# A change to a kernel

A Trainium2 kernel in Tile. Each change is traced through the code before it is run; then its result is given, and at the end why.

## The inputs

From the reference program:

~~~python
D_MODEL = 1024
BATCH = 1
SEQ = 256
DEPTH = 2
GRID_W = 64
MEM_LEN = 256
HEAD_DIM = 64
Q_BLOCK = 128
ROPE_THETA = 10000.0
LN_EPS = 1e-5
RMS_EPS = 1e-6
NA_HEADS = 4
NA_ROWS = 8
NA_COLS = 16
GQA_HEADS = 8
GQA_KV_HEADS = 2
GQA_GROUP = GQA_HEADS // GQA_KV_HEADS
MLA_HEADS = 4
MLA_Q_RANK = 256
MLA_KV_RANK = 128
MLA_NOPE = 64
MLA_ROPE = 32
MLA_V = 64
N_BRANCH = 3
A_WIDTH = NA_HEADS * HEAD_DIM
B_WIDTH = GQA_HEADS * HEAD_DIM
C_WIDTH = MLA_HEADS * MLA_V
IN_SPLITS = (A_WIDTH, A_WIDTH, A_WIDTH,
             B_WIDTH, GQA_KV_HEADS * HEAD_DIM, GQA_KV_HEADS * HEAD_DIM,
             MLA_Q_RANK, MLA_KV_RANK, MLA_ROPE,
             N_BRANCH * D_MODEL)
IN_COLS = sum(IN_SPLITS)
MEM_HEADS = 4
MEM_HEAD_DIM = D_MODEL // MEM_HEADS
D_FF = ((8 * D_MODEL // 3 + 127) // 128) * 128
N_EXPERTS = 8
TOP_K = 2
N_DENSE = (DEPTH + 1) // 2
N_MOE = DEPTH // 2
ALPHA = (2 * DEPTH) ** 0.25
BETA = (8 * DEPTH) ** -0.25
ATT_HEADS = D_MODEL // HEAD_DIM
MAX_REACH = 2048
def setup_inputs(seed=0):
    out = dict(first_inputs(seed))
    for name, value in second_inputs(seed + 1).items():
        if name != "x":
            out[name + "_2"] = value
    return out
def setup_inputs(seed=0):
    import zlib
    import numpy as np
    out = dict(_drawn_inputs(seed))
    spreads = {}
    factors = {'na_rpb': 2.83,
     'gqa_q_norm': 8.0,
     'gqa_k_norm': 8.0,
     'mla_q_norm': 4.377,
     'mla_kv_norm': 3.814,
     'ssm_a_re_2': 200.0,
     'ssm_glu_b_2': 8.0,
     'ssm_a_im_2': 30.76,
     'ssm_log_dt_2': 34.648,
     'ssm_b_re_2': 42.792,
     'ssm_b_im_2': 42.856,
     'ssm_c_re_2': 43.44,
     'ssm_c_im_2': 42.568}
    for name, (base, spread) in spreads.items():
        noise = np.random.default_rng([zlib.crc32(name.encode()), seed]).standard_normal(out[name].shape)
        drawn = base * np.exp(spread * noise) if base else spread * noise
        out[name] = jnp.asarray(drawn.astype(out[name].dtype))
    for name, factor in factors.items():
        out[name] = (out[name] * factor).astype(out[name].dtype)
    return out
~~~

## The kernel

This version passes the check below. Parts that the changes do not touch are left out, as marked.

~~~python
import math
from contextlib import ExitStack, contextmanager, nullcontext
import numpy as np
import concourse.bass as bass
import concourse.tile as tile
from concourse import mybir
from concourse.bass import ds, ts
F32 = mybir.dt.float32
F32R = mybir.dt.float32r
I32 = mybir.dt.int32
BF16 = mybir.dt.bfloat16
AF = mybir.ActivationFunctionType
ALU = mybir.AluOpType
AX = mybir.AxisListType
PSUM = bass.MemoryType.PSUM
P = 128
T = 256
D = 1024
DEPTH = 2
ALPHA = (2 * DEPTH) ** 0.25
LN_EPS = 1e-5
RMS_EPS = 1e-6
D_FF = 2816
NE = 8
NEG = -1e30
RAW, WHL, LNF = 6, 4, 2
QB = "naqk"
MSHARE, ESHARE = 0, 3
OSHARE = 0
PGA = False
# ... lines 31 to 44 stand in the diff
GXW = 1
GSAT = (4, 5)
SP = (4, 4, 4, 6)
SSMAT = (1, 2, 3, 4, 5, 6, 7)
SSMC = (1, 4)
XR, RR = 4, 2
ER, EX, EL, EY = 3, 1, 5, 24
EARLY = ([(0, i) for i in range(4, 9)] + [(ER, i) for i in range(5)] + [(EL, 0), (EL, 1)],
         [(EX, 16), (EX, 17), (0, EY)])
def AFF(nc):
    return nc.gpsimd
def ROTE(nc):
    return nc.vector
def SSE(nc):
    return nc.gpsimd
def NRM(nc):
    return nc.vector
HT = 128
C_LNG, C_LNB = 0, 56
C_MQ, C_MKV = 112, 116
C_PRE = 118
C_PSC = 134
C_D, C_GB = 150, 154
C_N = 158
class Cat:
    def __init__(self, *xs):
        self.at = [(x, k) for x in xs for k in range(x[0].shape[1])]
    def __getitem__(self, i):
        return _CatPart(self, i)
class _CatPart:
    def __init__(self, cat, i):
        self.cat, self.i = cat, i
    def __getitem__(self, key):
        x, k = self.cat.at[key[1]]
        return x[self.i][(key[0], k) + tuple(key[2:])]
class Net:
    def __init__(self, ctx, tc, I):
        self.tc, self.nc, self.I = tc, tc.nc, I
        nc = self.nc
        E = ctx.enter_context
        self.const = E(tc.tile_pool(name="const", bufs=1))
        self.rawpool, self.rawat = E(tc.tile_pool(name="raw", bufs=RAW)), dict(tag="raw")
        self.wh = E(tc.tile_pool(name="wh", bufs=WHL))
        self.wl = E(tc.tile_pool(name="wl", bufs=WHL))
        self.keep = E(tc.tile_pool(name="keep", bufs=1))
        self.act = None
        self.sm = E(tc.tile_pool(name="sm", bufs=2))
        self.pm = E(tc.tile_pool(name="pm", bufs=3, space=PSUM))
        self.pt = E(tc.tile_pool(name="pt", bufs=2, space=PSUM))
        self.ready = {}
        self.turn = self.share = self.spare = 0
        self.after = None
        self.step = None
        self.ring, self.ringat = None, -1
        self.cst = {}
        for n in ("ident", "pp"):
            t = self.const.tile(list(I[n].shape), F32, name=n)
            nc.sync.dma_start(t, I[n])
            self.cst[n] = t
        self.ident = self.cst["ident"]
        self.pp = self.cst["pp"]
    @contextmanager
    def phase(self, name):
        with self.tc.tile_pool(name=name, bufs=1, reuse_waits="tile") as p:
            old, self.act = self.act, p
            yield p
            self.act = old
    def mmps(self, name="ps", tag="ps"):
        return self.pm.tile([P, 512], F32, tag=tag, name=name, bufs={"ps": 3, "sc": 2, "pv": 1}[tag])
    def tps(self, name="tp"):
        return self.pt.tile([P, 512], F32, tag="tp", name=name)
    def bcast(self, row, n, tag, bufs=1):
        t = self.keep.tile([P, n], F32, tag=tag, name=tag, bufs=bufs)
        self.rowload(t, row)
        return t
    def rsqrt(self, out, var, n, eps, scale=1.0):
# ... lines 121 to 123 left out
        v.tensor_scalar(ve, var, scale, eps, op0=ALU.mult, op1=ALU.add)
# ... lines 125 to 134 left out
    def fetch(self, src, name="w"):
        k, n = src.shape
        raw = None
# ... lines 138 to 140 left out
        if raw is None:
# ... lines 142 to 146 left out
    def wtile(self, src, name="w"):
# ... lines 148 to 150 left out
        raw = self.ready.pop((src.tensor.name, src.offset), None)
        if raw is None:
# ... lines 153 to 155 left out
        after = None
# ... lines 157 to 159 left out
        queue = self.tc.issue_after(after.ins) if after else nullcontext()
        H = self.wh.tile([P, kb, n], F32R, tag="wh", name=f"{name}_h")
        L = self.wl.tile([P, kb, n], F32R, tag="wl", name=f"{name}_l")
# ... lines 163 to 172 left out
    def split(self, src, H, L, scale=None):
        nc = self.nc
        if scale is None:
            ins = nc.scalar.copy(H, src)
            nc.vector.tensor_tensor(L, src, H.bitcast(F32), op=ALU.subtract)
        else:
            ins = nc.scalar.activation(H, src, AF.Copy, scale=scale)
            nc.vector.scalar_tensor_tensor(L, src, scale, H.bitcast(F32), op0=ALU.mult, op1=ALU.subtract)
        return ins
    def mm3(self, ps, sH, sL, mH, mL, first, last, skip=False):
        mm = self.nc.tensor.matmul
        mm(ps, sH, mH, start=first, stop=False, skip_group_check=skip)
        mm(ps, sL, mH, start=False, stop=False, skip_group_check=skip)
        mm(ps, sH, mL, start=False, stop=last, skip_group_check=skip)
    def xT(self, kb, tag, bufs=1):
# ... lines 188 to 190 left out
        H = pool.tile([P, kb, T], F32R, tag=tag + "h", name=tag + "h", bufs=bufs)
        L = pool.tile([P, kb, T], F32R, tag=tag + "l", name=tag + "l", bufs=bufs)
        return H, L
    def lin_tok(self, x, w, c0, n, evac, name="w", tag="ps", lag=False):
# ... lines 195 to 197 left out
        ps = [self.mmps(tag=tag) for _ in range(2)]
# ... lines 199 to 204 left out
        for a in steps:
            H, L = self.wtile(w[a * P:min(kb, a + 2) * P, c0:c0 + n], name)
            go(0, a, H, L)
            if a in tail:
                late.append((1, a, H, L))
# ... lines 210 to 226 left out
    def feat_mm(self, x, w, c0, outs, name="w", bank=False):
        n = len(outs) - 1
        kb = w.shape[0] // P
        for a in range(0, kb, 4):
            b = min(kb, a + 4)
            H, L = self.wtile(w[a * P:b * P, c0:c0 + P * len(outs)], name)
# ... lines 233 to 236 left out
    def transpose_to(self, src, x, k0, half, nblk, gcol=None, bcol=None, scale=None):
        nc = self.nc
        xH, xL = x
        for a in range(0, nblk, 4):
# ... lines 241 to 247 left out
            if gcol is None:
                self.split(src3, hh, ll, scale)
            elif bcol is None:
                for k in range(a, b):
                    self.evacuated = self.split(src3[:, k - a], hh[:, k - a], ll[:, k - a], gcol[:, k:k + 1])
            else:
                f = self.sm.tile([P, 4, P], F32, tag="lnf", name="lnf", bufs=LNF)
                for k in range(a, b):
                    g, o = gcol[:, k:k + 1], bcol[:, k:k + 1]
                    if k - a < 3:
                        self.evacuated = nc.scalar.activation(f[:, k - a], src3[:, k - a], AF.Identity, scale=g,
                                                              bias=o)
# ... lines 260 to 266 left out
    def ln_stats(self, r, st=None):
# ... lines 268 to 271 left out
        if st is None:
# ... lines 273 to 278 left out
    def ln_scale(self, r, rs, nb):
        self.nc.scalar.activation(r[:, :512], r[:, :512], AF.Identity, scale=rs, bias=nb)
        self.nc.vector.tensor_scalar(r[:, 512:], r[:, 512:], rs, nb, op0=ALU.mult, op1=ALU.add)
    def layer_norm(self, r, idx, half, x):
        _, rs, nb = self.ln_stats(r)
        self.ln_scale(r, rs, nb)
        self.transpose_to(r, x, 0, half, 8, self.pp[:, C_LNG + 8 * idx:], self.pp[:, C_LNB + 8 * idx:])
    def affine(self, rs, idx, hs):
        v = self.nc.vector
        for c in range(2):
            sl = ts(c, 512)
            g = self.bcast(self.I["lng"][idx, sl], 512, "lngt")
            b = self.bcast(self.I["lnb"][idx, sl], 512, "lnbt")
            for r, h in zip(rs, hs):
                AFF(self.nc).tensor_tensor(h[:, sl], r[:, sl], g, op=ALU.mult)
                AFF(self.nc).tensor_tensor(h[:, sl], h[:, sl], b, op=ALU.add)
    def rowload(self, t, row):
        src = bass.AP(tensor=row.tensor, offset=row.offset, ap=[[0, P], [1, t.shape[-1]]])
        self.nc.sync.dma_start(t, src)
    def rtile(self):
        return self.keep.tile([P, D], F32, tag="rt", name="rt", bufs=2)
# ... lines 300 to 323 left out
    def residual(self, x, w, idx):
        r = self.residual_sum(x, w)
        xo = self.xT(8, "x")
        for t in range(2):
            self.layer_norm(r[t], idx, t, xo)
        self.affine(r, idx, self.h)
        return xo
    def att_scores(self, q, k):
        ps = self.mmps("sc", "sc")
# ... lines 333 to 337 left out
    def att_probs(self, ps, scale, bias=None, pr=None):
        nc, v = self.nc, self.nc.vector
        if pr is None:
# ... lines 341 to 345 left out
        if bias is not None:
            for i in range(2):
                v.tensor_tensor_reduce(pr[:, i], src[:, i], bias[:, i], scale, -3e38, op0=ALU.add, op1=ALU.max,
                                       accum_out=mx[:, i:i + 1])
            src, scale = pr, 1.0
        else:
            v.tensor_reduce(mx, src, axis=AX.X, op=ALU.max)
        v.tensor_scalar(ng, mx, -scale, None, op0=ALU.mult)
        for i in range(2):
            nc.scalar.activation(pr[:, i], src[:, i], AF.Exp, scale=scale, bias=ng[:, i:i + 1],
# ... lines 356 to 360 left out
    def att_pT(self, pr, parts=None):
# ... lines 362 to 367 left out
        if parts:
            pT = [self.act.tile([P, 2, T], F32R, tag=n, name=n, bufs=4) for n in parts]
            self.split(tp, *pT)
# ... lines 371 to 375 left out
        ps = self.mmps("pv", "pv")
# ... lines 377 to 399 left out
    def hybrid(self, x, l):
        nc, v, act = self.nc, self.nc.vector, self.act
        I = self.I
# ... lines 403 to 423 left out
        for t in range(2):
# ... lines 425 to 428 left out
            nc.scalar.activation(sq, cz[:, :256], AF.Square, scale=1.0 / 16, accum_out=ss[:, 0:1])
            nc.scalar.activation(sq[:, :128], cz[:, 256:], AF.Square, scale=128 ** -0.5, accum_out=ss[:, 1:2])
# ... lines 431 to 433 left out
            self.transpose_to(cz, cx, 0, t, 2, gcol=self.pp[:, C_MQ + 2 * l:])
            self.transpose_to(cz[:, 256:], cx, 2, t, 1, gcol=self.pp[:, C_MKV + l:])
# ... lines 436 to 454 left out
            self.rope(kr, kr, cosc[:, t], sinc[:, t], 16, tmp[:, :, 4:])
            v.tensor_copy(kc[t][:, :, 64:], kr.to_broadcast([P, 4, 32]))
            for src, dst in ((qc[t], qcT), (kc[t], kcT)):
                tp = self.tps()
                for h in range(4):
                    nc.tensor.transpose(tp[:96, ts(h, P)], src[:, h], self.ident)
                nc.scalar.copy(dst[:, :, ts(t, P)], tp[:96].rearrange("p (b q) -> p b q", q=P))
        self.lin_tok(x, w, 512, 512, ev(0, 512), name="wb")
        self.lin_tok(x, w, 1024, 512, ev(512, 512), name="wb")
        yT = self.xT(8, "x")
        def attend(pairs, y0, scale, bias=None):
            def finish(b, hs, pTs):
                o = self.att_pv([vv for _, _, vv in hs], pTs)
                self.split(o, yT[0][:, y0 + b], yT[1][:, y0 + b])
            for b, hs in enumerate(pairs):
                pTs = []
                for i, (q, k, _) in enumerate(hs):
                    pr = None
                    if bias is not None:
                        pr = act.tile([P, 2, T], F32, tag="pr", name="nab", bufs=4)
                        nc.sync.dma_start(pr, bias[2 * b + i].rearrange("(t q) k -> q t k", q=P))
                    pTs.append(self.att_pT(self.att_probs(self.att_scores([q], [k]), scale, pr, pr)))
                finish(b, hs, pTs)
        def hv(f, h):
            return [f[t][:, h * 64:h * 64 + 64] for t in range(2)]
        za = [z[t][:, 0:256] for t in range(2)]
        zv = [z[t][:, 896:1024] for t in range(2)]
        na = [[(qkT[64 * i:64 * i + 64, b], qkT[64 * i:64 * i + 64, 2 + b], hv(za, 2 * b + i)) for i in range(2)]
              for b in range(2)]
        attend(na, 0, 1.0, I["nab"][l])
        qb = act.tile([P, 4, T], F32, tag=QB, name="qb")
        kb = act.tile([P, T], F32, tag="kb", name="kb")
        for t in range(2):
            qk = z[t][:, 256:896].rearrange("p (h d) -> p h d", d=64)
            sq = act.tile([P, 10, 64], F32, tag="scrA", name="gsq")
            ss = self.sm.tile([P, 10], F32, tag="gss", name="gss")
            rr = self.sm.tile([P, 10], F32, tag="grr", name="grr")
            nc.scalar.activation(sq, qk, AF.Square)
            v.tensor_reduce(ss, sq, axis=AX.X, op=ALU.add)
            self.rsqrt(rr, ss, 10, RMS_EPS, 1.0 / 64)
            v.tensor_tensor(sq, qk, rr.unsqueeze(2).to_broadcast([P, 10, 64]), op=ALU.mult)
            v.tensor_tensor(sq[:, :8], sq[:, :8], gn[:, 0:1].to_broadcast([P, 8, 64]), op=ALU.mult)
            v.tensor_tensor(sq[:, 8:], sq[:, 8:], gn[:, 1:2].to_broadcast([P, 2, 64]), op=ALU.mult)
            qr = qk
            tmp = act.tile([P, 2, 10, 32], F32, tag="scrC", name="gtmp")
            self.rope(qr, sq, cosb[:, t], sinb[:, t], 32, tmp)
            tp = self.tps()
            for b in range(4):
                nc.tensor.transpose(tp[:, ts(b, P)], qr[:, 2 * b:2 * b + 2, :].rearrange("p h d -> p (h d)"), self.ident)
            nc.scalar.copy(qb[:, :, ts(t, P)], tp.rearrange("p (b q) -> p b q", q=P))
            tp = self.tps()
            nc.tensor.transpose(tp[:, :P], qr[:, 8:10, :].rearrange("p h d -> p (h d)"), self.ident)
            nc.scalar.copy(kb[:, ts(t, P)], tp[:, :P])
        def gq(h):
            r = slice(64 * (h // 4), 64 * (h // 4) + 64)
            return (qb[r, h % 4], kb[r], hv(zv, h // 4))
        ml = [[(qcT[:, 2 * b + i], kcT[:, 2 * b + i], [vc[t][:, 2 * b + i] for t in range(2)]) for i in range(2)]
              for b in range(2)]
        attend(ml, 6, 96 ** -0.5)
        attend([[gq(2 * b), gq(2 * b + 1)] for b in range(4)], 2, 0.125)
        gt, mg, mx = {}, [], []
        def gates(br, c):
            for t in range(2):
                gt[br, c, t] = act.tile([P, 512], F32, tag=f"gt{t}", name=f"gt{t}", bufs=3)
            self.lin_tok(x, w, 1952 + 1024 * br + 512 * c, 512,
                         lambda t, ps: nc.scalar.activation(gt[br, c, t], ps, AF.Tanh, scale=0.5), name="wg")
        def project(br, nm, k0, kn, c):
            def ev_p(t, ps):
                g, m = gt[br, c, t], mg[t][:, ts(c, 512)]
# ... lines 524 to 531 stand in the diff
        def more(n):
            for _ in range(n):
                if todo:
                    gates(*todo.pop(0))
        more(3)
        mg.extend((self.rtile(), self.rtile()))
        for br in BRO:
            nm, k0, kn = branches[br]
            if br == BRO[2]:
                mx = self.xT(8, "x")
            for c in range(2):
                project(br, nm, k0, kn, c)
                if br == BRO[2]:
                    for t in range(2):
                        self.transpose_to(mg[t][:, ts(c, 512)], mx, 4 * c, t, 4, scale=0.5)
                more(1)
        return mx
    def mem_x(self, tag):
        x = self.xT(8, tag)
        self.mem = self.act
        m = self.act.tile([P, 2, D], F32, tag="mraw", name="mraw")
        self.nc.sync.dma_start(m, self.I["mem"].rearrange("(t p) c -> p t c", p=P))
        for t in range(2):
            self.transpose_to(m[:, t], x, 0, t, 8)
        return x
    def memory_k(self, l, memx, part):
        if part == 0:
            self.km = [self.kvp.tile([P, 8, T], F32R, tag="km" + q, name="km" + q) for q in "hl"]
        k = self.km
        self.lin_feat(memx, self.I["mem_wkv"][l], 256 * part, 256,
                      lambda b, ps: self.split(ps, *(a[:, 2 * part + b] for a in k)), name="wmk")
    def memory_v(self, l, memx, c0, n):
        if c0 == 0:
            self.vm = [self.act.tile([P, 2, D], F32R, tag="vm" + q, name="vm" + q) for q in "hl"]
        vm = self.vm
        self.lin_tok(memx, self.I["mem_wkv"][l], D + c0, n,
                     lambda t, ps: self.split(ps, *(a[:, t, c0:c0 + n] for a in vm)), name="wmv")
    def fill(self, memx, l, items, spare=0):
        self.spare = spare
        for i in items:
            if isinstance(i, tuple):
                self.memory_v(l, memx, *i)
            else:
                self.memory_k(l, memx, i)
        self.spare = 0
    def memory_attention(self, x, l, memx):
        nc, act = self.nc, self.act
        I = self.I
        self.fill(memx, l, FILL[l][0], SP[0])
        q = [self.mem.tile([P, 8, T], F32R, tag="mraw", name="qmh"), act.tile([P, 8, T], F32R, tag="qml", name="qml")]
        self.lin_feat(x, I["mem_wq"][l], 0, D, lambda b, ps: self.split(ps, q[0][:, b], q[1][:, b]), name="wmq")
        yT = self.xT(8, "x")
        pTs = []
        for h in range(4):
            ps = self.mmps("sc", "sc")
            for t in range(2):
                for j in range(2):
                    b = 2 * h + j
                    self.mm3(ps[:, ts(t, T)], q[0][:, b, ts(t, P)], q[1][:, b, ts(t, P)], self.km[0][:, b],
                             self.km[1][:, b], j == 0, j == 1)
            pTs.append(self.att_pT(self.att_probs(ps, 1.0 / 16), ("pTh", "pTl")))
        self.fill(memx, l, FILL[l][1])
        for h in range(4):
            ps = self.mmps("pv", "pv")
            for j in range(2):
                for kb in range(2):
                    vs = [a[:, kb, h * 256 + j * P:h * 256 + j * P + P] for a in self.vm]
                    self.mm3(ps[:, ts(j, T)], *vs, pTs[h][0][:, kb], pTs[h][1][:, kb], kb == 0, kb == 1)
            self.split(ps.rearrange("p (j q) -> p j q", q=T), yT[0][:, 2 * h:2 * h + 2], yT[1][:, 2 * h:2 * h + 2])
        return yT
    def ffn(self, x, l):
# ... lines 603 to 605 left out
        for c in range(11):
# ... lines 607 to 609 left out
            for j, ps in enumerate(pss):
# ... lines 611 to 613 left out
                self.split(s, hid[0][:, 2 * c + j], hid[1][:, 2 * c + j])
        return self.residual(hid, self.I["ffn_w_down"][0], 3 + 3 * l)
    def moe_setup(self, idx):
# ... lines 617 to 623 left out
            v.tensor_copy(self.cst[n + "16"], self.cst[n])
        rr = act.tile([P, 8, NE], F32, tag="rtr", name="rtr")
        nc.sync.dma_start(rr, self.I["moe_router"][0].rearrange("(k p) e -> p k e", p=P))
        self.rgb = act.tile([P, 8, 2, NE], F32, tag="rgb", name="rgb")
        for i, c in enumerate((C_LNG, C_LNB)):
            col = self.pp[:, c + 8 * idx:c + 8 * idx + 8].unsqueeze(2).to_broadcast([P, 8, NE])
            v.tensor_tensor(self.rgb[:, :, i], rr, col, op=ALU.mult)
        ps = self.mmps("rsum", "pv")
        for k in range(8):
            nc.tensor.matmul(ps[:, :2 * NE], self.cst["ones"], self.rgb[:, k].rearrange("p i e -> p (i e)"),
                             start=(k == 0), stop=(k == 7))
        self.rsum = act.tile([P, 2, NE], F32, tag="rsum", name="rsum")
        v.tensor_copy(self.rsum, ps[:, :2 * NE].rearrange("p (i e) -> p i e", e=NE))
    def prefetch(self, part):
        nc, act = self.nc, self.act
        if part == 0:
            hid = [act.tile([P, 22, P], F32, tag=t, name="early") for t in ("ehh", "ehl")]
            hid = [t.rearrange("p k t -> p (k t)") for t in hid]
            room = [t[:, 1024 * i:1024 * i + 1024] for t in hid for i in range(2)]
            room += [[t[:, 2048:2560] for t in hid]]
            t = self.rotp.tile([P, 4, 1024], F32, tag="rot", name="early")
            room += [t[:, i] for i in range(4)] + [self.rotp.tile([P, 1024], F32, tag="ssck", name="early")]
            room += [[self.keep.tile([P, 512], F32, tag=n, name="early") for n in ("lngt", "lnbt")]]
            room += [[self.sm.tile([P, 512], F32, tag="lnf", name="early", bufs=LNF) for _ in range(2)]]
        else:
            room = [act.tile([P, 1024], F32, tag=f"xg{q}", name="early", bufs=3) for q in "hl"]
            room += [[act.tile([P, 512], F32, tag=f"y{q}", name="early") for q in "hl"]]
        at = [(c + d, a) for c in range(0, 2560, 512) for d in (0, D_FF) for a in range(0, 8, 2)]
        for (e, i), t in zip(EARLY[part], room):
            c0, a = at[i]
            src = self.I["moe_w_gu"][0, e][a * P:(a + 2) * P, c0:c0 + 512]
            if isinstance(t, list):
                t = [u.unsqueeze(1) for u in t]
                for k in range(2):
                    nc.sync.dma_start(t[k][:, 0], src[k * P:k * P + P])
            else:
                t = t.rearrange("p (k c) -> p k c", k=2)
                nc.sync.dma_start(t, src.rearrange("(k p) c -> p k c", p=P))
            self.ready[src.tensor.name, src.offset] = t
    def logits(self, r, c):
        nc = self.nc
        if c == 0:
            self.lgps = [self.mmps("lg", "sc") for t in range(2)]
            self.rf = [self.act.tile([P, 8, P], F32, tag="xgh", name="rf", bufs=3) for t in range(2)]
        a = 4 * c
        for t in range(2):
            if c:
                self.stats.append(self.ln_stats(r[t])[1:])
            f = self.rf[t]
            tp = self.tps()
            for k in range(4):
                nc.tensor.transpose(tp[:, ts(k, P)], r[t][:, ts(a + k, P)], self.ident)
            nc.scalar.copy(f[:, a:a + 4], tp.rearrange("p (k q) -> p k q", q=P))
        for t in range(2 * c):
            for k in range(8):
                nc.tensor.matmul(self.lgps[t][:, :NE], self.rf[t][:, k], self.rgb[:, k, 0],
                                 start=(k == 0), stop=(k == 7))
    def route(self, r):
        nc, v, act = self.nc, self.nc.vector, self.act
        mm = nc.tensor.matmul
        sh = [P, 2, NE]
        def small(name, s=sh):
            return act.tile(s, F32, tag=name, name=name)
        lg = small("rlg")
        self.stats = []
        self.logits(r, 1)
        for t in range(2):
            rs, nb = self.stats[t]
# ... lines 692 to 705 stand in the diff
        self.mask = small("rmask")
        self.anchor = v.tensor_scalar(self.mask, rank, 1.5, None, op0=ALU.is_lt)
        ps = self.mmps("pos", "pv")
        up, on = self.cst["upper16"], self.cst["ones16"]
        mm(ps[:, :16], up, m16.rearrange("p t e -> p (t e)"), start=True, stop=False)
        mm(ps[:, 8:16], on, m16[:, 0], start=False, stop=True)
        for t in range(2):
            mm(ps[:, 16:24], on, m16[:, t], start=(t == 0), stop=(t == 1))
        self.pos = small("rpos")
        v.tensor_copy(self.pos, ps[:, :16].rearrange("p (t e) -> p t e", e=NE))
        cm = small("rcm", [P, 1])
        v.tensor_reduce(cm, ps[:, 16:24], axis=AX.X, op=ALU.max)
        self.cmax = act.tile([P, 1], I32, tag="rcmi", name="rcmi")
        v.tensor_copy(self.cmax, cm)
        self.lg = lg
    def gates(self):
        nc, v, act = self.nc, self.nc.vector, self.act
        sh = [P, 2, NE]
        lg = self.lg
        mx = act.tile([P, 2], F32, tag="rmx", name="rmx")
        self.gate = act.tile(sh, F32, tag="rgate", name="rgate")
        v.tensor_reduce(mx, lg, axis=AX.X, op=ALU.max)
        v.tensor_tensor(self.gate, lg, mx.unsqueeze(2).to_broadcast(sh), op=ALU.subtract)
        nc.scalar.activation(self.gate, self.gate, AF.Exp)
        v.tensor_tensor(self.gate, self.gate, self.mask, op=ALU.mult)
        v.tensor_reduce(mx, self.gate, axis=AX.X, op=ALU.add)
        v.reciprocal(mx, mx)
        v.tensor_tensor(self.gate, self.gate, mx.unsqueeze(2).to_broadcast(sh), op=ALU.mult)
    def pick(self, pos, e0):
        pt = self.act.tile([P, 2, 2, P], F32R, tag="ptm", name="ptm", bufs=2)
        for i in range(2):
            for t in range(2):
                ins = self.nc.vector.tensor_scalar(
                    pt[:, t, i], self.cst["iota128"], pos[:, t, e0 + i:e0 + i + 1], self.mask[:, t, e0 + i:e0 + i + 1],
                    op0=ALU.is_equal, op1=ALU.mult)
        return pt, ins
    def experts(self, acc, base, pairs):
        nc, v, act = self.nc, self.nc.vector, self.act
        mm = nc.tensor.matmul
        pos = self.pos
        if base:
            pos = act.tile([P, 2, NE], F32, tag="rpos2", name="rpos2")
# ... lines 748 to 754 stand in the diff
            for f in range(8):
                ps = self.tps("xg")
                n = 0
                for t in range(2):
                    for q in range(2):
# ... lines 760 to 765 stand in the diff
                self.expert(e0 + i, xg[i], pt[:, :, i], acc, base + e0 + i == 0)
    def expert(self, e, xg, pt, acc, first):
        nc, v, act = self.nc, self.nc.vector, self.act
        mm = nc.tensor.matmul
        wgu, wd = self.I["moe_w_gu"][0, e], self.I["moe_w_down"][0, e]
        tp = self.tps("pT")
        ptf = pt.bitcast(F32)
        for t in range(2):
            nc.tensor.transpose(tp[:, ts(t, P)], ptf[:, t], self.ident)
        for t in range(2):
            mm(tp[:, 256:257], ptf[:, t], self.gate[:, t, e:e + 1], start=(t == 0), stop=(t == 1))
        ps_ = act.tile([P, 2, P], F32R, tag="pslot", name="pslot", bufs=2)
        nc.scalar.copy(ps_, tp[:, :256].rearrange("p (t s) -> p t s", s=P))
        gs = self.sm.tile([P, 1], F32, tag="gslot", name="gslot", bufs=2)
        v.tensor_copy(gs, tp[:, 256:257])
        hid = [act.tile([P, 22, P], F32R, tag=f"eh{q}", name=f"eh{q}") for q in "hl"]
        for c in range(6):
            n = min(512, D_FF - 512 * c)
            pa, pg = self.mmps("ea"), self.mmps("eg", "sc")
            for ps, c0 in ((pa, 512 * c), (pg, D_FF + 512 * c)):
                for a in range(0, 8, 2):
                    H, L = self.wtile(wgu[a * P:(a + 2) * P, c0:c0 + n], "we")
                    for k in range(2):
                        self.mm3(ps[:, :n], xg[0][:, a + k], xg[1][:, a + k], H[:, k], L[:, k],
                                 a + k == 0, a + k == 7)
            s = act.tile([P, 512], F32, tag="es", name="es", bufs=2)
            nc.scalar.activation(s[:, :n], pa[:, :n], AF.Silu)
            ins = v.tensor_tensor(s[:, :n], s[:, :n], pg[:, :n], op=ALU.mult)
            if c == 4:
                self.last = ins
            if self.step and e in SSMAT and c in SSMC:
                self.step(ins)
            tp = self.tps("eT")
            nb = n // P
            for k in range(nb):
                nc.tensor.transpose(tp[:, ts(k, P)], s[:, ts(k, P)], self.ident)
            self.split(tp[:, :n].rearrange("p (k t) -> p k t", t=P), hid[0][:, 4 * c:4 * c + nb],
                       hid[1][:, 4 * c:4 * c + nb])
        py = [self.mmps("ey"), self.mmps("ey", "sc")]
        for c in range(2):
            for a in range(0, 22, 2):
                H, L = self.wtile(wd[a * P:(a + 2) * P, ts(c, 512)], "wd")
                for k in range(a, a + 2):
                    self.mm3(py[c], hid[0][:, k], hid[1][:, k], H[:, k - a], L[:, k - a], k == 0, k == 21)
            yh = act.tile([P, 512], F32R, tag="yh", name="yh")
            yl = act.tile([P, 512], F32R, tag="yl", name="yl")
            self.split(py[c], yh, yl, gs)
            for t in range(2):
                o = self.mmps("eo", "ps" if t and e == NE - 1 and c and EO else "pv")
                mm(o, ps_[:, t], yh, start=True, stop=False)
                mm(o, ps_[:, t], yl, start=False, stop=True)
                a = acc[t][:, ts(c, 512)]
                if first:
                    v.scalar_tensor_tensor(a, a, ALPHA, o, op0=ALU.mult, op1=ALU.add)
                else:
                    v.tensor_tensor(a, a, o, op=ALU.add)
# ... lines 822 to 833 stand in the diff
        self.prefetch(1)
        hs = [self.keep.tile([P, 2, D], F32R, tag="x" + q, name="hs" + q, bufs=2) for q in "hl"]
        self.hs = [[a[:, t] for t in range(2)] for a in hs]
# ... lines 837 to 860 stand in the diff
        own = [lambda: None] * RAW
        self.ring = own + [lambda t=t: t for t in more[:XR]]
        self.ring += [lambda: self.rtile().rearrange("p (k c) -> p k c", c=512)] * RR
        self.share = MSHARE
        self.spare, self.after = SPARE, last
        steps = between()
        self.step = lambda ins: self.behind(ins, steps)
        self.experts(acc, 0, range(0, NE, 2))
        for _ in steps:
            pass
        self.share, self.step, self.after, self.ring = 0, None, None, None
        self.accst = [act.tile([P, 2, 6], F32, name=f"accst{t}") for t in range(2)]
        for t in range(2):
            self.ln_sums(acc[t], self.accst[t])
        ahead = {}
        for w, c0, a in after[:RAW]:
            src = w[a * P:(a + 2) * P, c0:c0 + 512]
            ahead[src.tensor.name, src.offset] = self.fetch(src, "we")
        n = nc.values_load(self.cmax[0:1, 0:1], min_val=0, max_val=T)
        with self.tc.If(n > P):
            main = self.rawpool, self.rawat
            self.rawpool, self.rawat = self.keep, dict(tag="rt", bufs=2)
            self.experts(acc, P, range(0, NE, 2))
            for t in range(2):
                self.ln_sums(acc[t], self.accst[t])
            self.rawpool, self.rawat = main
        self.ready.update(ahead)
    def behind(self, ins, steps):
        with self.tc.issue_after(ins.ins):
            next(steps, None)
    def moe_norm(self, idx, l):
        nc, v, act = self.nc, self.nc.vector, self.act
        g, b = (act.tile([P, D], F32, tag=f"xg{q}", name=f"xg{q}", bufs=3) for q in "hl")
        self.rowload(g, self.I["lng"][idx])
        self.rowload(b, self.I["lnb"][idx])
        gp = act.tile([P, 2, 8], F32, tag="gpre", name="gpre")
        for i, c in enumerate((C_LNG, C_LNB)):
            v.tensor_tensor(gp[:, i], self.pp[:, c + 8 * idx:c + 8 * idx + 8],
                            self.pp[:, C_PRE + 8 * l:C_PRE + 8 * l + 8], op=ALU.mult)
        x = self.xT(8, "x")
        for t in range(2):
            _, rs, nb = self.ln_stats(self.h[t], self.accst[t])
            for c in range(2):
                if MD:
                    v.tensor_scalar(self.h[t][:, ts(c, 512)], self.h[t][:, ts(c, 512)], rs, nb, op0=ALU.mult,
                                    op1=ALU.add)
            if not MD:
                self.ln_scale(self.h[t], rs, nb)
            self.transpose_to(self.h[t], x, 0, t, 8, gp[:, 0], gp[:, 1])
        for t in range(2):
            nc.gpsimd.tensor_tensor(self.h[t], self.h[t], g, op=ALU.mult)
            nc.gpsimd.tensor_tensor(self.h[t], self.h[t], b, op=ALU.add)
        return x
    def rms_scale(self, tmp, after):
        nc, v, act = self.nc, self.nc.vector, self.act
        one = act.tile([P, P], F32, tag=tmp[0], name="rone", bufs=tmp[1])
        nc.gpsimd.memset(one, 1.0)
        ss = self.sm.tile([P, 2], F32, tag="pn_s", name="pn_s")
        rs = act.tile([P, 2], F32, name="pn_r")
        for t in range(2):
            with self.tc.issue_after(after.ins):
                nc.scalar.activation(self.rtile(), self.h[t], AF.Square, accum_out=ss[:, t:t + 1])
        self.rsqrt(rs, ss, 2, RMS_EPS, 1.0 / D)
        ps = self.tps("row")
        for t in range(2):
            dg = act.tile([P, P], F32, tag=tmp[0], name="rdg", bufs=tmp[1])
            v.tensor_scalar(dg, self.ident, rs[:, t:t + 1], None, op0=ALU.mult)
            nc.tensor.matmul(ps[:, ts(t, P)], one, dg, start=True, stop=True)
# ... lines 929 to 931 left out
    def post_norm(self, x, w, l, out=None):
# ... lines 933 to 936 left out
        def ev(c):
            def f(t, ps):
# ... lines 939 to 946 left out
                for d in range(2):
                    sl = ts(d, 512)
                    v.scalar_tensor_tensor(self.h[t][:, sl], y[t][:, sl], rs, self.h[t][:, sl],
                                           op0=ALU.mult, op1=ALU.add)
                    if out is not None:
                        nc.sync.dma_start(out[ts(t, P), sl], self.h[t][:, sl])
            return f
        self.lin_tok_pair(x, w, ev)
    def pre_norm(self, l):
        x = self.xT(8, "x")
        for t in range(2):
            self.transpose_to(self.h[t], x, 0, t, 8, self.pp[:, C_PRE + 8 * l:])
# ... lines 959 to 982 left out
    def ssm_prepare(self):
        nc, v, act = self.nc, self.nc.vector, self.act
        I = self.I
        S = [P, 16]
        rot = self.rotp
        def small(name):
            return (rot if name == "ss_r" else act).tile(S, F32, tag=name, name=name)
# ... lines 990 to 996 left out
        dt, xr, th = small("ss_dt"), small("ss_x"), small("ss_th")
# ... lines 998 to 1002 left out
        self.decay = small("ss_r")
        v.scalar_tensor_tensor(self.decay, q, 1.0, s, op0=ALU.add, op1=ALU.mult)
        em = small("ss_em")
# ... lines 1006 to 1013 left out
        k, tr = small("ss_k"), small("ss_tr")
# ... lines 1015 to 1019 left out
        ph, pl = small("ss_ph"), small("ss_pl")
# ... lines 1021 to 1027 left out
        hf, h2, sn, cs = small("ss_hf"), small("ss_h2"), small("ss_sn"), small("ss_cs")
# ... lines 1029 to 1035 left out
        re, im, ct, t1 = small("ss_re"), small("ss_im"), small("ss_ct"), small("ss_t1")
# ... lines 1037 to 1042 left out
        nr, kr, ki = small("ss_nr"), small("ss_kr"), small("ss_ki")
# ... lines 1044 to 1056 left out
        for p0 in range(0, 16, 8):
# ... lines 1058 to 1062 left out
            t5 = act.tile(B, F32, tag="ssct", name="ssct")
# ... lines 1064 to 1076 left out
        for q4 in range(0, 16, 2):
# ... lines 1078 to 1081 left out
            f = act.tile(B, F32, tag="ssc0", name="ssf")
            g = act.tile(B, F32, tag="ssc1", name="ssg")
# ... lines 1084 to 1090 left out
            for j, off in ((1, 0.0), (0, 0.25)):
# ... lines 1092 to 1096 left out
                nc.scalar.activation(self.rot[:, j, q4:q4 + 2], g, AF.Sin, scale=2 * math.pi)
        self.nsin = rot.tile([P, 16], F32, name="nsin")
        v.tensor_scalar(self.nsin, self.rot[:, 1, :, HT], -1.0, None, op0=ALU.mult)
    def ssm(self, u):
# ... lines 1101 to 1105 left out
        for po in range(4):
            del zs[:]
            for pq in range(4):
# ... lines 1109 to 1143 left out
                zs.append(m1)
# ... lines 1145 to 1152 left out
            v.scalar_tensor_tensor(y, y, self.pp[:, C_D + po:C_D + po + 1], ps[:, :T], op0=ALU.mult, op1=ALU.add)
# ... lines 1154 to 1157 left out
            nc.scalar.activation(t2, t2, AF.Tanh, scale=math.sqrt(2 / math.pi))
            v.scalar_tensor_tensor(y, t2, 1.0, y, op0=ALU.add, op1=ALU.mult)
            yield
    def silu2(self, dst, ps, row):
        s = self.sm.tile([P, T], F32, tag="sil", name="sil", bufs=2)
        (self.nc.gpsimd if PSIL else self.nc.vector).tensor_tensor(dst, ps, row, op=ALU.mult)
        self.nc.scalar.activation(s, dst, AF.Tanh, scale=0.5)
        self.nc.vector.scalar_tensor_tensor(dst, s, 1.0, dst, op0=ALU.add, op1=ALU.mult)
    def causal_probs(self, pr, q, k, scale, bias):
        nc, v = self.nc, self.nc.vector
        ps = self.mmps("sc", "sc")
# ... lines 1169 to 1173 left out
        for i, c in enumerate(cols):
            v.tensor_tensor_reduce(pr[:, c], ps[:, c], bias[:, c], scale, -3e38, op0=ALU.add, op1=ALU.max,
                                   accum_out=mx[:, i:i + 1])
        v.tensor_scalar(ng, mx, -1.0, None, op0=ALU.mult)
        for i, a in enumerate(parts):
            nc.scalar.activation(a, a, AF.Exp, bias=ng[:, i:i + 1], accum_out=sm[:, i:i + 1])
        v.reciprocal(sm, sm)
        for i, a in enumerate(parts):
            nc.scalar.activation(a, a, AF.Copy, scale=sm[:, i:i + 1])
# ... lines 1183 to 1191 left out
        ps = self.mmps("pv", "pv")
# ... lines 1193 to 1198 left out
    def even(self, x):
        nc, v, act = self.nc, self.nc.vector, self.act
        I = self.I
# ... lines 1202 to 1205 left out
        bias = act.tile([P, 3 * P], F32, name="dil_bias")
        nc.sync.dma_start(bias, I["dil_bias"])
# ... lines 1208 to 1213 left out
        def scaled(dst):
            return lambda t, ps: nc.scalar.activation(dst(t), ps, AF.Copy, scale=rs[:, t:t + 1])
# ... lines 1216 to 1232 left out
        def attend(b):
            pr = self.rtile()
            pTs = [self.causal_pT(self.causal_probs(pr[:, 512 * i:512 * i + 3 * P],
                                                    *(a[64 * i:64 * i + 64, b] for a in qkT), 0.125, bias))
# ... lines 1237 to 1243 left out
            self.split(m, mx[0][:, b], mx[1][:, b], 0.5)
# ... lines 1245 to 1273 left out
        with self.phase("glu"):
            smx = self.xT(4, "smx")
            gx = self.xT(4, "sgx")
            for b in range(0, 4, GXW):
                self.split(y[:, b:b + GXW], gx[0][:, b:b + GXW], gx[1][:, b:b + GXW], 0.5)
            hb = self.sm.tile([P, 4], F32, tag="ghb", name="ghb", bufs=1)
            v.tensor_scalar(hb, self.pp[:, C_GB:C_GB + 4], 0.5, None, op0=ALU.mult)
            def glu(b, ps):
                s = self.sm.tile([P, T], F32, tag="sil", name="sil", bufs=2)
                nc.scalar.activation(s, ps, AF.Tanh, scale=0.5, bias=hb[:, b:b + 1])
                v.scalar_tensor_tensor(s, s, 1.0, y[:, b], op0=ALU.add, op1=ALU.mult)
                v.tensor_tensor(s, s, gs[:, b], op=ALU.mult)
                self.split(s, smx[0][:, b], smx[1][:, b], 0.125)
# ... lines 1287 to 1291 left out
    def odd(self, x, out):
        nc, v, act = self.nc, self.nc.vector, self.act
        I = self.I
# ... lines 1295 to 1302 left out
        def pool(b, ps):
# ... lines 1304 to 1318 left out
            self.split(m, mixed[0][:, b], mixed[1][:, b])
# ... lines 1320 to 1323 left out
        for g in range(4):
            def ev(b, ps, g=g):
                b = 4 * g + b
                s = self.sm.tile([P, T], F32, tag="sil", name="sil", bufs=2)
                v.scalar_tensor_tensor(s, ps, self.pp[:, C_PSC + b:C_PSC + b + 1], gs[:, b],
                                       op0=ALU.mult, op1=ALU.mult)
                self.split(s, yx[0][:, b], yx[1][:, b], 0.5)
# ... lines 1331 to 1334 left out
        I = self.I
# ... lines 1336 to 1368 left out
def layout(inputs):
    f = np.float32
    a = {n: np.ascontiguousarray(v) for n, v in inputs.items()}
    I = {n: a[n] for n in (
        "w_in", "gqa_q_norm", "gqa_k_norm", "mla_w_uq", "mla_w_ukv", "w_proj_a", "w_proj_b", "w_proj_c", "w_out",
        "mem_wq", "mem_wkv", "mem_wo", "ffn_w_gu", "ffn_w_down", "moe_router", "moe_w_gu", "moe_w_down",
        "post_norm_2", "even_w_in_2", "even_w_out_2", "ssm_glu_w_2", "odd_w_in_2", "pool_w_2", "odd_w_out_2")}
# ... lines 1376 to 1381 left out
    lng = np.concatenate([a["emb_ln_g"][None], a["ln_g"].reshape(6, D)])
    lnb = np.concatenate([a["emb_ln_b"][None], a["ln_b"].reshape(6, D)])
    I["lng"], I["lnb"] = lng, lnb
    I["pp"] = np.ascontiguousarray(np.concatenate([cols(v) for v in (
        lng, lnb, a["mla_q_norm"], a["mla_kv_norm"], a["pre_norm_2"], a["pool_scale_2"], a["ssm_d_2"],
# ... lines 1387 to 1418 left out
    mult = (dl <= 128).astype(int) + (dl % 4 == 0) + (dl % 16 == 0)
    mult = np.where(dl >= 0, mult, 0)
# ... lines 1421 to 1428 left out
    e = np.arange(NE)
    tri = np.stack([e[None, :] > e[:, None], e[None, :] < e[:, None]], axis=1).astype(f)
    I["tri"] = np.broadcast_to(tri.reshape(-1), (P, 2 * NE * NE)).copy()
# ... lines 1432 to 1439 left out
    arrays, I = {}, {}
    for n, v in layout(inputs).items():
        arrays[f"in_{n}_dram"] = v
        I[n] = nc.dram_tensor(f"in_{n}_dram", v.shape, mybir.dt.from_np(v.dtype), kind="ExternalInput").ap()
# ... lines 1444 to 1448 left out
~~~

## The check

Each version is built for the chip and then run in the instruction-level simulator with its race detector on. The run must end, and the outputs must be finite and agree with the reference within bounds. A version can fail by a data race, a semaphore race, a deadlock, NaN or inf, wrong values, a read of memory that it has not written, or a refusal by the build. The simulator fills memory that was never written with NaN and refuses most reads of bytes that still belong to an earlier tile. Tile gives a tile its slot at its first write; tiles of one tag take their slots in the order in which the code first writes them, while other ready work may be reordered; a deadlock over slots is found when the kernel is built.

## Change 1, to the kernel above

~~~diff
--- before.py
+++ after.py
@@ -31,14 +31,11 @@
 PSIL = False
 ESTEP = (2, 2, 2, 1, 6)
 OPOOL = (1, 4)
-SPARE = 4
+SPARE = 0
 BRO = (0, 1, 2)
 SPW = 4
-ADDP = (1,)
 PQ1 = False
 EO, MD = True, True
-HC = 1
-MO = True
 V0, V1, V2, V3 = (0, 512), (512, 512), (512, 256), (768, 256)
 START = (0, 1, 2, 3)
 FILL = (((V0, V2), (V3,)), ((V0, V2), (V3,)), ((0, 1), (2, 3)))
@@ -524,8 +521,8 @@
                 if br == BRO[0]:
                     v.scalar_tensor_tensor(m, g, 1.0, ps, op0=ALU.add, op1=ALU.mult)
                 else:
-                    v.scalar_tensor_tensor(g, g, 1.0, ps, op0=ALU.add, op1=ALU.mult)
-                    (nc.gpsimd if br in ADDP else v).tensor_tensor(m, m, g, op=ALU.add)
+                    v.scalar_tensor_tensor(ps, g, 1.0, ps, op0=ALU.add, op1=ALU.mult)
+                    v.tensor_tensor(m, m, ps, op=ALU.add)
             self.lin_tok((yT[0][:, k0:k0 + kn], yT[1][:, k0:k0 + kn]), I[nm][l], 512 * c, 512, ev_p, name="wp")
         branches = (("w_proj_a", 0, 2), ("w_proj_b", 2, 4), ("w_proj_c", 6, 2))
         todo = [(br, c) for br in BRO for c in range(2)]
@@ -692,14 +689,15 @@
             c = self.sm.tile([P, NE], F32, tag="rlc", name="rlc")
             v.scalar_tensor_tensor(c, self.rsum[:, 0], nb, self.rsum[:, 1], op0=ALU.mult, op1=ALU.add)
             v.scalar_tensor_tensor(lg[:, t], self.lgps[t][:, :NE], rs, c, op0=ALU.mult, op1=ALU.add)
-        cmp = act.tile([P, 2, NE, 2, NE], F32, tag="ssct", name="rcmp")
+        cmp, rank = (act.tile([P, 512], F32, tag="es", name=n, bufs=2) for n in ("rcmp", "rrank"))
+        cmp = cmp[:, :4 * NE * NE].rearrange("p (t e i f) -> p t e i f", t=2, e=NE, i=2)
         s4 = [P, 2, NE, NE]
         other, own = lg.unsqueeze(2).to_broadcast(s4), lg.unsqueeze(3).to_broadcast(s4)
         v.tensor_tensor(cmp[:, :, :, 0], other, own, op=ALU.is_gt)
         v.tensor_tensor(cmp[:, :, :, 1], other, own, op=ALU.is_ge)
         c3 = cmp.rearrange("p t e i f -> p t (e i f)")
         v.tensor_tensor(c3, c3, self.cst["tri"].unsqueeze(1).to_broadcast([P, 2, 2 * NE * NE]), op=ALU.mult)
-        rank = small("rrank")
+        rank = rank[:, :2 * NE].rearrange("p (t e) -> p t e", e=NE)
         v.tensor_reduce(rank, cmp.rearrange("p t e i f -> p t e (i f)"), axis=AX.X, op=ALU.add)
         m16 = act.tile(sh, BF16, tag="rmask16", name="rmask16")
         v.tensor_scalar(m16, rank, 1.5, None, op0=ALU.is_lt)
@@ -748,7 +746,7 @@
             v.tensor_scalar(pos, self.pos, -float(base), None, op0=ALU.add)
         for e0 in pairs:
             if self.slots is None:
-                with self.tc.issue_after(self.last.ins) if MO and e0 else nullcontext():
+                with self.tc.issue_after(self.last.ins) if e0 else nullcontext():
                     self.slots = self.pick(pos, e0)
             pt, self.slots = self.slots[0], None
             xg = [[act.tile([P, 8, P], F32R, tag=f"xg{q}", name=f"xg{q}", bufs=3) for q in "hl"] for i in range(2)]
@@ -760,6 +758,8 @@
                         mm(ps[:, :2 * P], self.hs[q][t][:, ts(f, P)], pt[:, t].rearrange("p i s -> p (i s)"),
                            start=(n == 0), stop=(n == 3))
                         n += 1
+                o = ps[:, :2 * P]
+                nc.scalar.activation(o, o, AF.Identity, scale=self.gcol[:, f:f + 1], bias=self.bcol[:, f:f + 1])
                 for i in range(2):
                     self.split(ps[:, ts(i, P)], xg[i][0][:, f], xg[i][1][:, f])
             for i in range(2):
@@ -822,12 +822,7 @@
     def moe(self, x, w, idx, between, after):
         nc, v, act = self.nc, self.nc.vector, self.act
         self.moe_setup(idx)
-        gb = []
-        for c in range(2):
-            for n, tag in (("lng", ("es", "yh")[c]), ("lnb", ("es", "yl")[c])):
-                t = act.tile([P, 512], F32, tag=tag, name=n, bufs=2 - c)
-                gb.append(t)
-                self.rowload(t, self.I[n][idx, ts(c, 512)])
+        self.gcol, self.bcol = self.pp[:, C_LNG + 8 * idx:], self.pp[:, C_LNB + 8 * idx:]
         r = self.residual_sum(x, w, lambda r: self.logits(r, 0))
         self.prefetch(0)
         self.route(r)
@@ -837,24 +832,20 @@
         acc = self.h
         for t in range(2):
             self.ln_scale(r[t], *self.stats[t])
-        self.slots = self.pick(self.pos, 0)
-        for t in range(2):
             for c in range(2):
                 sl = ts(c, 512)
-                h = self.h[t][:, sl]
-                behind = self.anchor if t + c == 0 or not MO else self.slots[1]
-                with self.tc.issue_after(behind.ins):
-                    eng = v if t and c == HC else nc.gpsimd
-                    eng.tensor_tensor(h, r[t][:, sl], gb[2 * c], op=ALU.mult)
-                    ins = eng.tensor_tensor(h, h, gb[2 * c + 1], op=ALU.add)
-                    if eng is nc.gpsimd:
-                        last = ins
-                    self.split(h, self.hs[0][t][:, sl], self.hs[1][t][:, sl])
-        if MO:
-            self.gates()
-        else:
-            with self.tc.issue_after(self.anchor.ins):
-                self.gates()
+                self.split(r[t][:, sl], self.hs[0][t][:, sl], self.hs[1][t][:, sl])
+        self.slots = self.pick(self.pos, 0)
+        self.gates()
+        for c in range(2):
+            gb = []
+            for n, tag in (("lng", ("es", "yh")[c]), ("lnb", ("es", "yl")[c])):
+                gb.append(act.tile([P, 512], F32, tag=tag, name=n, bufs=2 - c))
+                self.rowload(gb[-1], self.I[n][idx, ts(c, 512)])
+            for t in range(2):
+                h = self.h[t][:, ts(c, 512)]
+                nc.gpsimd.tensor_tensor(h, r[t][:, ts(c, 512)], gb[0], op=ALU.mult)
+                last = nc.gpsimd.tensor_tensor(h, h, gb[1], op=ALU.add)
         more = [t[:, 4 * i:4 * i + 4].rearrange("p (k a) t -> p k (a t)", a=2)
                 for t in (self.keep.tile([P, 8, T], F32, tag="x" + q, name="more", bufs=2) for q in "hl")
                 for i in range(2)]
~~~

### Trace

1. The hunks in order.
 - Constants: `SPARE` 4 to 0; `ADDP`, `HC`, `MO` removed.
 - `project`: the product goes into the PSUM tile `ps`, and the add moves to the Vector engine.
 - `route`: `rcmp` and `rrank` become two tiles of tag `es` (bufs 2, [128, 512]).
 - `experts`: `MO` leaves the `issue_after` condition; an in-place ScalarE affine is added on the gather's PSUM columns 0 to 255.
 - `moe` top: the four `lng`/`lnb` loads (tags `es`, `es`, `yh`, `yl`) go; `gcol`/`bcol` are set.
 - `moe` body: `hs` is split from the normalised `r`; pick and gates follow; then the four row loads and the GpSimd affine into `h`.

2. Removed names. In the printed lines, `ADDP`, `HC` and `MO` occur only in lines the diff rewrites. Lines left out cannot be checked.

3. `v.scalar_tensor_tensor(ps, g, 1.0, ps, ...)`: is it legal? It has one PSUM input, one SBUF input and an fp32 PSUM output. The Trainium skill's PSUM page allows VectorE at most one tensor input from PSUM and 4-byte writes. Then `v.tensor_tensor(m, m, ps, op=ALU.add)` also has one PSUM input. `m` was written for `BRO[0]` by the unchanged branch. Both instructions depend on each other through `ps`, and Tile makes the waits. Closed.

4. `rcmp`: 2*8*2*8 = 256 floats of 512, and the rearrange gives t=2, e=8, i=2, f=8, the old shape. `rank` uses 16 floats and the reduce writes all of them. Both are written in order cmp, rank, and both are released after `m16`, `mask` and the other printed reads. Two `es` slots hold them together, so nothing blocks here.

5. Does the affine moved behind the gather keep the values? `ps` has features on partitions (block `f`) and slots on columns. `gcol[:, f:f + 1]` is column `C_LNG + 8 * idx + f`, the same indexing that `layer_norm` uses through `transpose_to`. The gather is one-hot, so g*x+b per selected token equals gathering g*x+b. Empty slots hold `bcol` instead of 0: their column of `pt` is zero, so `gs` is 0 and `ps_` has a zero row, and a finite value times zero adds nothing. ScalarE reads and writes fp32 in PSUM with SBUF pointer scalars, which is legal. The values hold.

6. `h` itself: `nc.gpsimd.tensor_tensor(h, r..., gb[0])` then `+ gb[1]`; all operands are SBUF. `acc = self.h` gets the full layer norm, as before. Fine as arithmetic.

7. Slots of the moved row loads. For c=0 both tiles take `es`, after cmp and rank; these are released by then. For c=1 the tags are `yh` and `yl` with `bufs=2 - c` = 1. Who else writes `yh` and `yl`? `prefetch(1)`: `room += [[act.tile([P, 512], F32, tag=f"y{q}", name="early") for q in "hl"]]`. It has three rooms, and `EARLY[1]` has three entries, the third `(0, EY)` = (0, 24), so this room is used.

8. Order of first writes in those tags. Before the change: gb c=1 at the top of `moe`, then `early` in `prefetch(1)`, which waited for the affine. After it: `self.prefetch(1)` still stands above `hs = [...]`, and the gb loads now come below. So `early` takes the single `yh` and `yl` slots first, and gb c=1 can be written only once `early` is released.

9. When is `early` released? It sits in `self.ready` until a `wtile` call pops that key. `at` has 8 entries per 512 columns, so index 24 is c0=1536, d=0, a=0: expert 0, loop `c == 3`, first chunk of `pa`. Its H and L come after chunks 0 to 23 of expert 0 in tags `wh` and `wl` (4 slots each), which are first written in code order. So gb c=1 waits for chunks 0 to 23 to have been split, with the matmuls that free their `wh`/`wl` slots.

10. Can chunks 0 to 23 run without gb c=1? `es` tiles for c=0, 1, 2 need only gb c=0 released, which the c=0 GpSimd pass does. `acc` is updated after the whole of gate/up, so it does not matter yet. What of the weight fetches?

11. The ring: `own` is `RAW` = 6 entries, then `more[:XR]` = 4, then `[lambda: self.rtile()...] * RR` = 2, a cycle of 12. `EARLY[0]` supplies expert 0 chunks 4 to 8. Chunks needing a ring fetch among 0 to 23 are 0 to 3 and 9 to 23, which is 19. Counting one ring entry per fetch, entries 0 to 3 go to chunks 0 to 3, entries 4 to 9 to chunks 9 to 14, and entries 10 and 11, the two `rt` tiles, to chunks 15 and 16. The lines of `fetch` that advance the ring are left out, but 19 exceeds 12 from any starting point, so both `rt` entries fall before chunk 24.

12. Who holds tag `rt` (keep, bufs 2) then? `residual_sum` is left out, so its allocation of `r` is not printed. `rtile` gives [P, D] fp32 tiles, the shape that `r[t][:, sl]` slices, and is the only printed helper method for such tiles. If `r[0]` and `r[1]` are those two slots, both stay live until the c=1 affine, since `r[t][:, ts(1, 512)]` is its input. In the earlier code that affine needed only rows loaded at the top.

13. The cycle then is: the fetch of chunk 15 into `rt` waits for `r[0]`; `r[0]` waits for the GpSimd multiply with c=1; that waits for gb c=1 in `yh`; `yh` waits for `early` to be read by chunk 24; chunk 24 waits, by `wh` order, for chunk 15. No member can move, and no reordering of ready work helps, because each edge is a slot or a data dependency.

14. A second edge: `self.spare, self.after = SPARE, last`, with `last` now the t=1, c=1 GpSimd add. In `wtile`, `self.tc.issue_after(after.ins)` queues same-engine instructions behind `last`. If a GpSimd split of an earlier chunk comes under it, the same loop closes sooner. The condition is left out; it can only add to step 13.

15. Remaining places. `pick(self.pos, 0)` before the experts sets `self.slots`; for e0 of 2 and more `self.last` exists from the c=4 pass of expert e0−1. In the second pass (`base` = 128), `gcol` and `bcol` still stand. No fault there.

16. Weighing. Values, PSUM operands and shapes hold. The row loads for c=1 moved behind `early` in single-slot tags, while `early` is consumed only after ring entries that reuse `r`'s storage. The one inferred link is that `r` lies in `rt`. The forecast is a slot deadlock, found at build.

Verdict before the run: it deadlocks (chance of passing: 8 in 100).

### Result

The version deadlocked.

~~~text
DeadlockException: Deadlock detected!
Tile lngt_26882 (needed by I-26883, InstDMACopy from kernel.py::294) is waiting for a slot of tag 'lngt' (without tag= or offset=, a tile's tag is its name) of pool 'keep' (bufs=1); all of that tag's slots are held by early_8597.
Tile lnbt_26884 (needed by I-26885, InstDMACopy from kernel.py::294) is waiting for a slot of tag 'lnbt' (without tag= or offset=, a tile's tag is its name) of pool 'keep' (bufs=1); all of that tag's slots are held by early_8598.
Tile lng_8756 (needed by I-8757, InstDMACopy from kernel.py::294) is waiting for a slot of tag 'yh' of pool 'moe' (bufs=1); all of that tag's slots are held by early_8714.
Tile lnb_8758 (needed by I-8759, InstDMACopy from kernel.py::294) is waiting for a slot of tag 'yl' of pool 'moe' (bufs=1); all of that tag's slots are held by early_8715.
Tile rt_9043 (needed by I-9044, InstDMACopy from kernel.py::142) is waiting for a slot of tag 'rt' (without tag= or offset=, a tile's tag is its name) of pool 'keep' (bufs=2); all of that tag's slots are held by rt_8423, rt_8424.
Tile ssc0_13054 (needed by I-13057, InstDMACopy from kernel.py::1056) is waiting for a slot of tag 'ssc0' (without tag= or offset=, a tile's tag is its name) of pool 'moe' (bufs=1); all of that tag's slots are held by ssc0_12345.
Tile ssc1_13055 (needed by I-13058, InstDMACopy from kernel.py::1056) is waiting for a slot of tag 'ssc1' (without tag= or offset=, a tile's tag is its name) of pool 'moe' (bufs=1); all of that tag's slots are held by ssc1_12346.
Tile we_r_9243 (needed by I-9244, InstDMACopy from kernel.py::142) is waiting for a slot of tag 'raw' of pool 'raw' (bufs=6); all of that tag's slots are held by we_r_9079, we_r_9091, we_r_9103, we_r_9115, we_r_9127, we_r_9139.
If the tiles on a line above must be live at the same time, raise bufs= for their tag or give some of them another tag.
  line 1436, in kernel: with tile.TileContext(nc, schedule_with_timeline_sim=True) as tc:
~~~

## Trying a fix

Steps 7 to 13 found it: lng_8756 and lnb_8758 wait in yh and yl behind early_8714 and early_8715, and rt_9043 waits behind rt_8423 and rt_8424. Tracing `self.prefetch(1)` after the affine gives the rows those single slots first.

~~~diff
--- before.py
+++ after.py
@@ -827,5 +827,4 @@
         self.prefetch(0)
         self.route(r)
-        self.prefetch(1)
         hs = [self.keep.tile([P, 2, D], F32R, tag="x" + q, name="hs" + q, bufs=2) for q in "hl"]
         self.hs = [[a[:, t] for t in range(2)] for a in hs]
@@ -847,4 +846,5 @@
                 nc.gpsimd.tensor_tensor(h, r[t][:, ts(c, 512)], gb[0], op=ALU.mult)
                 last = nc.gpsimd.tensor_tensor(h, h, gb[1], op=ALU.add)
+        self.prefetch(1)
         more = [t[:, 4 * i:4 * i + 4].rearrange("p (k a) t -> p k (a t)", a=2)
                 for t in (self.keep.tile([P, 8, T], F32, tag="x" + q, name="more", bufs=2) for q in "hl")
~~~

The c=1 rows enter empty `yh` and `yl` slots, so the affine can finish and free both `rt` tiles; the early weights follow, still registered before `experts`. No tile is added, and the order within `xgh` and `xgl` stays. The remaining risk is a value or slot fault in left-out lines that the deadlock hid, such as one tied to `SPARE = 0`; it weighs little. Chance of passing: 86 in 100.

The patched version passed the check.

The pass confirms that the order of first writes in `yh` and `yl` closed the loop, though not on a chip, where the patched version was not run. It cures the fault and keeps the whole change. The `early` loads in those two tags give up starting before the c=1 affine. Moving only the c=1 row loads above `self.prefetch(1)` is another place to mend, untested. That `rt` holds `r` rests on left-out lines.

## Why change 1 failed

The rule that decides the case is that tiles of one tag take their slots in the order in which the code first writes them; it is stated in the check, and `bufs=2 - c` leaves one slot for c=1. The kernel before the change used the same tags, but loaded the rows at the top of `moe`, ahead of `self.prefetch(1)`.

On a chip. The build stops while the instructions are being ordered, so no program exists and nothing reaches a chip.

The trace in hindsight. The forecast was right, by the real cause. Steps 8, 9 and 13 decided it, and they hold.

Step 11's "chunks 15 and 16" assumes that the ring starts at entry 0; the advancing lines are left out and the message names no chunk, though the step's count of 19 fetches against 12 entries covers any start. Step 12 inferred that `r` lies in `rt`; the message shows both `rt` slots held, likely by `r`. Step 14's second edge was a guess on an unprinted condition. The patched version keeps that `last` and passed, so it was no deadlock of its own there.

To carry over. When a load is moved below a prefetch that writes the same single-slot tag, find where the prefetched tile is consumed, and check whether anything before that point needs storage that the moved load's readers still hold.
